# A change to a kernel

A Trainium2 kernel in raw Bass. Each change is traced through the code before it is run; then its result is given, and at the end why.

## The inputs

From the reference program:

~~~python
D_MODEL = 1024
BATCH = 1
SEQ = 256
DEPTH = 2
GRID_W = 64
CTX_LEN = 256
RET_HEADS = 4
RET_DK = 128
RET_DV = 256
RET_CHUNK = 128
RET_GAMMA_EXP0 = 5
NA_HEADS = 8
NA_DH = 64
NA_KH_MAX = 8
NA_KW = 16
FOU_GROUPS = 4
FOU_DG = 128
N_BRANCH = 3
D_FF = 2816
ROPE_BASE = 10000.0
LN_EPS = 1e-6
RET_QK_W = RET_HEADS * RET_DK
RET_V_W = RET_HEADS * RET_DV
NA_W = NA_HEADS * NA_DH
FOU_W = FOU_GROUPS * FOU_DG
SPLIT_SIZES = (RET_QK_W, RET_QK_W, RET_V_W, RET_V_W, NA_W, NA_W, NA_W, FOU_W, N_BRANCH * D_MODEL)
SPLIT_POINTS = tuple(sum(SPLIT_SIZES[:i + 1]) for i in range(len(SPLIT_SIZES) - 1))
D_IN = sum(SPLIT_SIZES)
DEEPNORM_ALPHA = (2 * DEPTH) ** 0.25
DEEPNORM_BETA = (8 * DEPTH) ** -0.25
kernel_name = 'hybrid_retention_natten_fnet_prefix_trunk'
~~~

The reference program's inputs, by name, type and shape:

~~~text
x: float32 [1, 256, 1024]
c: float32 [1, 1024]
ctx: float32 [1, 256, 1024]
c_ctx: float32 [1024]
ada_w: float32 [2, 1024, 9216]
ada_b: float32 [2, 9216]
ln_w: float32 [2, 3, 1024]
ln_b: float32 [2, 3, 1024]
ffa_w1: float32 [2, 1024, 2816]
ffa_w3: float32 [2, 1024, 2816]
ffa_w2: float32 [2, 2816, 1024]
mix_w_in: float32 [2, 1024, 8192]
ret_decay_logit: float32 [2, 2, 4]
ret_gn_w: float32 [2, 1024]
ret_gn_b: float32 [2, 1024]
ret_w_out: float32 [2, 1024, 1024]
na_rpb: float32 [2, 8, 15, 31]
na_w_out: float32 [2, 512, 1024]
fou_w_out: float32 [2, 512, 1024]
mix_w_o: float32 [2, 1024, 1024]
ffb_w1: float32 [2, 1024, 2816]
ffb_w3: float32 [2, 1024, 2816]
ffb_w2: float32 [2, 2816, 1024]
~~~

## The kernel

This version passes the check below. Parts that the changes do not touch are left out, as marked.

~~~python
import itertools
from contextlib import ExitStack
import concourse.bass as bass
from concourse import mybir
F32 = mybir.dt.float32
F32R = mybir.dt.float32r
ALU = mybir.AluOpType
ACT = mybir.ActivationFunctionType
AXX = mybir.AxisListType.X
P = 128
D = 1024
KD = D // P
# ... lines 13 to 33 left out
SUBS = 3 * DEPTH
AR = 2
# ... lines 36 to 54 left out
def plan():
    at, u = {}, 0
    def put(name, n):
        nonlocal u
        at[name] = u
# ... lines 60 to 73 left out
    at["end"] = u
    return at
def trunk(nc, io, out):
# ... lines 77 to 79 left out
    with ctx:
        def sem(name):
            return ctx.enter_context(nc.semaphore(name))
        def sb(name, shape, dt=F32, scope=ctx):
            return scope.enter_context(nc.sbuf_tensor(name, shape, dt))
        ps = ctx.enter_context(nc.psum_tensor("ps", [P, 8, 512], F32))
        adaT = sb("adaT", [P, DEPTH, 72])
        modT = sb("modT", [P, 2, 2, KD, 2])
        ident = sb("ident", [P, P])
# ... lines 89 to 97 left out
        c2 = sb("c2", [P, 2, KD])
        st = sb("st", [P, 2, 2, 12])
# ... lines 100 to 106 left out
        x = sb("x_res", [P, NT, D])
# ... lines 108 to 112 left out
        araw = sb("araw", [P, AR, D])
        acc = sb("acc", [P, 2, D])
        gateB = sb("gateB", [P, 2, D])
        gbias = sb("gbias", [P, D])
        crow = gbias[0:KD, 0:2 * P].rearrange("k (a p) -> k a p", a=2)
        class Scope(ExitStack):
            tag = ""
        with Scope() as s:
            lnw, lnb = sb("lnw", [P, D], scope=s), sb("lnb", [P, D], scope=s)
            tA, tB = sb("tA", [P, 2, D], scope=s), sb("tB", [P, 2, D], scope=s)
            adarow = tA[0:72, 1, 0:2 * P].rearrange("p (l c) -> p l c", l=DEPTH)
            pad = tA[0:NH * RPB_R, 0, 0:DEPTH * TAB].rearrange("p (l c) -> p l c", l=DEPTH)
        with Scope() as s:
            rv = sb("rv", [P, NT, RH * DV], scope=s)
            dist = sb("dist", [P, 4, 2, SEQ], scope=s)
        with Scope() as s:
            fu = sb("fu", [P, FG, TOK], scope=s)
            fA = sb("fA", [P, 2, 2, 2 * P], scope=s)
        with Scope() as s:
            nk = sb("nk", [P, 4, TOK], scope=s)
            nv = sb("nv", [P, NT, NH, P], scope=s)
        with Scope() as s:
            oh = sb("oh", [P, KD, TOK], F32R, scope=s)
            sg = sb("sg", [P, 3, TOK], scope=s)
        sb("low", [P, 6, D])
        with Scope() as ffn:
            g = sb("g", [P, KF, TOK], scope=ffn)
# ... lines 140 to 146 stand in the diff
                kq = sb("kq", [P, 8, TOK], scope=s)
                dec = sb("dec", [P, 2, 4, SEQ], scope=s)
                dec2 = sb("dec2", [P, 2, SEQ], scope=s)
                rp = sb("rp", [P, 2, 4, SEQ], scope=s)
                rq2 = sb("rq2", [P, 2, 2, SEQ], scope=s)
                sb("before_dft", [P, 768], scope=s)
                dft_d = sb("dft_d", [P, 2 * P], scope=s)
                dft_n = sb("dft_n", [P, 2, 2, SEQ], scope=s)
            with Scope() as s:
                stage_m = (sb("stage_h_m", [P, KD, SEQ], F32R, scope=s), sb("stage_l_m", [P, KD, SEQ], F32R, scope=s))
                wo_x = sb("wo_x", [P, RING, 2, UN], F32R, scope=s)
            fh = sb("fh", [P, FG, TOK], F32R, scope=mix)
            fl = sb("fl", [P, FG, TOK], F32R, scope=mix)
            with Scope() as s:
                nq = sb("nq", [P, NH, TOK], scope=s)
            ah = sb("ah", [P, FG, TOK], F32R, scope=mix)
            al = sb("al", [P, FG, TOK], F32R, scope=mix)
            with Scope() as s:
                bias = sb("bias", [P, 4, LT, SEQ], scope=s)
                prob = sb("prob", [P, 4, TOK], scope=s)
                probT = sb("probT", [P, 2, TOK], scope=s)
            with Scope() as s:
                ol = sb("ol", [P, KD, TOK], F32R, scope=s)
# ... lines 170 to 175 left out
        shift_in, scale_in = [[sem(f"{n}{k}") for k in range(KD)] for n in ("shift_in", "scale_in")]
        scale_done = sem("scale_done")
        scale_copied, shift_turned, shift_taken, shift_ctx = [sem(n) for n in ("scale_copied", "shift_turned", "shift_taken", "shift_ctx")]
        lg_abs, lg_exp, lg_ready = sem("lg_abs"), sem("lg_exp"), sem("lg_ready")
        ada_loaded = [sem(f"ada_loaded{i}") for i in range(AR)]
        ada_step, adab_turned, adab_copied, adab_ready = [sem(n) for n in ("ada_step", "adab_turned", "adab_copied", "adab_ready")]
        gbias_in, first_mm, ada_mm, mod_taken, gate_ready, mods_ready = [sem(n) for n in ("gbias_in", "first_mm", "ada_mm", "mod_taken", "gate_ready", "mods_ready")]
# ... lines 183 to 297 left out
        MERGE_ADA = KD + 2
        MERGE_PACE = ((2, 2, 2, 0, 3, 3, 2, 0), (2, 2, 2, 2, 2, 2, 2, 0))
        MERGE_LOADS = ((0, 2, 2, 2, 2, 3, 2, 1), (0, 2, 2, 2, 2, 2, 2, 2))
        ada_ops = list(itertools.accumulate((chunk_streams(s, w) for i in range(-1, SUBS) for s, w in chunks(i) for _ in range(KD)),
                                            initial=0))
        def load_bias(queue, l, h):
            for r in range(ROWS):
                row = (l * NH + h) * RPB_R + 7 - r
                src = bass.AP(tab.tensor, offset=row * TAB, ap=[[1, GRID_W], [TAB, ROWS], [1, GRID_W]])
                part = (r % 2) * GRID_W
                queue.dma_start(bias[part:part + GRID_W, h % 4, r // 2, :].rearrange("p (r c) -> p r c", r=ROWS), src)\
                     .then_inc(bias_in[h % 4], 16)
        block = ctx.enter_context(nc.Block())
        @block.sync
        def _(sp):
            def unit(u, src):
                if u >= RING:
                    sp.wait_ge(w_split, u - RING + 1)
                s = u % RING
                k = src.shape[1]
                sp.dma_start(raw[:, s, :].rearrange("p (k n) -> p k n", k=k), src).then_inc(loaded[s], 16)
            def ada_load(i, n):
                s, w = chunks(i)[n // KD]
                kt, m = n % KD, ada0(i) + n
                if m >= AR:
                    sp.wait_ge(ada_step, ada_ops[m - AR + 1])
                sp.dma_start(araw[:, m % AR, :], io["ada_w"][s // 3, kt * P:(kt + 1) * P, bass.ds((s % 3 * 3 + w) * D, D)])\
                  .then_inc(ada_loaded[m % AR], 16)
            def gate_bias(i):
                if i:
                    sp.wait_ge(gate_ready, gate_halves(i))
                c = (i % 3 * 3 + 2) * D
                sp.dma_start(gbias[:], io["ada_b"][i // 3, c:c + D].partition_broadcast(P)).then_inc(gbias_in, 16)
            def rows(w, c0, n, k0=0, k1=KD):
                return w[k0 * P:k1 * P, bass.ds(c0, n)].rearrange("(k p) n -> p k n", p=P)
# ... lines 333 to 340 stand in the diff
                    sp.wait_ge(g_sum, 5 + 40 * (i // 3 + 1))
                elif i >= 1:
                    sp.wait_ge(x_ready, post0(i))
                sp.dma_start(lnw[:], io["ln_w"][i // 3, i % 3].partition_broadcast(P)).then_inc(ln_in, 16)
                sp.dma_start(lnb[:], io["ln_b"][i // 3, i % 3].partition_broadcast(P)).then_inc(ln_in, 16)
            def ffn(i):
                l, w = i // 3, "ffa" if i % 3 == 0 else "ffb"
                w1, w3, w2 = io[w + "_w1"][l], io[w + "_w3"][l], io[w + "_w2"][l]
                u = AT["w13", i]
                n_ada = KD * len(chunks(i))
                issued = 0
                pace = FFN_ADA if i + 1 < SUBS else LAST_ADA
                for q, (p, lo, hi) in enumerate(ffn_steps(i)):
                    unit(u + 2 * q, rows(w1, p * P, P))
                    upto = min(n_ada, sum(pace[:max(q - 4, 0)]) + AR)
                    for n in range(issued, upto):
                        ada_load(i, n)
                    issued = upto
                    unit(u + 2 * q + 1, rows(w3, p * P, P))
                    if i == 0 and q == 2:
                        for t in range(LT):
                            sp.dma_start(x[:, LT + t, :], io["ctx"][0, t * P:(t + 1) * P, :]).then_inc(ctx_in, 16)
# ... lines 363 to 370 left out
            def mixer(l):
                i = 3 * l + 1
                win = io["mix_w_in"][l]
# ... lines 374 to 377 left out
                for k in range(KD):
                    unit(AT["rv", l] + k, rows(win, C_RV, D, k, k + 1))
# ... lines 380 to 383 left out
                for n in range(AR):
# ... lines 385 to 388 left out
                for j in range(4):
                    unit(AT["nv", l] + j, rows(win, C_NV, 512, 2 * j, 2 * j + 2))
                    if j:
                        ada_load(i, AR + j - 1)
                for n in range(AR + 3, MERGE_ADA):
                    ada_load(i, n)
                for h in range(4, NH):
                    sp.wait_ge(n_max, n0[l] + len(n_items[l]) // 4 * (h // 2 - 2) + 3 + h % 2)
                    load_bias(sp, l, h)
                u = AT["merge", l]
                for mm in range(KD):
# ... lines 400 to 402 left out
                    unit(v + 1, rows(io["ret_w_out"][l], c, P))
                    unit(v + 2, rows(win, c + (C_GT + D), P))
                    unit(v + 3, rows(io["na_fou_w_out"][l], c, P))
                    for n in range(MERGE_LOADS[l][mm]):
                        ada_load(i, MERGE_ADA + sum(MERGE_LOADS[l][:mm]) + n)
                    unit(v + 4, rows(win, c + (C_GT + 2 * D), P))
                for q in range(KD):
                    unit(AT["wo", l] + q, rows(io["mix_w_o"][l], 0, D, q, q + 1))
# ... lines 411 to 415 left out
            sp.wait_ge(x_ready, post0(SUBS - 1) + 1)
            sp.dma_start(out[0, 0:P, :], x[:, 0, :]).then_inc(stored, 16)
            for h in range(2):
                sp.wait_ge(x_ready, post0(SUBS - 1) + 2 + h)
                sp.dma_start(out[0, P:2 * P, h * 512:(h + 1) * 512], x[:, 1, h * 512:(h + 1) * 512]).then_inc(stored, 16)
            sp.wait_ge(stored, 16 * 3)
        @block.scalar
        def _(act):
# ... lines 424 to 533 left out
            def tables(q):
                if HEAD <= q < HEAD + 4:
                    dst, name = ((swap, "k_swap"), (ropeC, "k_rope_c"), (ropeS, "k_rope_s"), (wmask, "k_wmask"))[q - HEAD]
                    act.dma_start(dst[:], io[name]).then_inc(const_in, 16)
                elif HEAD + 4 <= q < HEAD + 4 + DEPTH:
                    l = q - HEAD - 4
                    act.dma_start(gnw[:, l, :], io["ret_gn_w"][l].rearrange("(k p) -> p k", p=P), allow_slow_non_contiguous=True).then_inc(const_in, 16)
                    act.dma_start(gnb[:, l, :], io["ret_gn_b"][l].rearrange("(k p) -> p k", p=P), allow_slow_non_contiguous=True).then_inc(const_in, 16)
                elif q == HEAD + 4 + DEPTH:
                    act.dma_start(lgt[:], io["ret_decay_logit"].rearrange("l d h -> (l d h)").partition_broadcast(P)).then_inc(const_in, 16)
# ... lines 544 to 606 left out
            def mixer(l):
# ... lines 608 to 620 left out
                act.dma_start(dist[:], io["k_dist"]).then_inc(dist_in, 16)
                act.dma_start(dft_d[:], io["k_dft_d"]).then_inc(dft_in, 16)
                act.dma_start(dft_n[:], io["k_dft_n"]).then_inc(dft_in, 16)
# ... lines 624 to 684 left out
            act.sem_inc(g_sig, 3)
            act.dma_start(ident[:], io["k_ident"]).then_inc(ident_in, 16)
            for t in range(LT):
                act.dma_start(x[:, t, :], io["x"][0, t * P:(t + 1) * P, :]).then_inc(x_in, 16)
            act.wait_ge(c_turned, 2)
            A.activation(c2s, ps[:, 5, 0:2 * KD].rearrange("p (a k) -> p a k", a=2), ACT.Sigmoid).then_inc(c_sig, 1)
            for l in range(DEPTH):
                act.dma_start(adarow[:, l, :], io["ada_b"][l].rearrange("(r c) -> r c", c=P)).then_inc(adab_in, 16)
            act.wait_ge(pad_zero, 1)
            for l in range(DEPTH):
                act.dma_start(pad[:, l, 48:48 + RPB_C], io["na_rpb"][l].rearrange("h r c -> (h r) c")).then_inc(pad_in, 16)
# ... lines 696 to 704 left out
        @block.gpsimd
        def _(pool):
# ... lines 707 to 712 left out
            def rstd(which, i, t, done):
                m = mv[:, which, t]
                if not eps_vec(which, i, t):
                    link(G.tensor_scalar(m[:, 1:2], m[:, 1:2], EPS, None, ALU.add))
                ins = G.tensor_tensor(m[:, 2:3], m[:, 1:2], nhalf[:, 0:1], ALU.pow)
                if which == 0 or (i, t) in VEC_TILES:
                    ins.then_inc(done, 1)
                    return
                link(ins)
                link(G.tensor_tensor(m[:, 3:4], m[:, 0:1], m[:, 2:3], ALU.mult))
                G.tensor_scalar(m[:, 3:4], m[:, 3:4], -1.0, None, ALU.mult).then_inc(done, 1)
# ... lines 724 to 737 left out
            for l in range(DEPTH):
# ... lines 739 to 751 left out
                for h in range(NH):
                    pool.wait_ge(bias_in[h % 4], 16 * ROWS * (l * NH // 4 + h // 4 + 1))
                    b = bias[:, h % 4].rearrange("p q (r c) -> p (q r) c", c=GRID_W)
                    G.tensor_tensor(b, b, wmask[:].unsqueeze(1).broadcast_to([P, LT * ROWS, GRID_W]), ALU.add)\
# ... lines 756 to 758 left out
        @block.vector
        def _(dve):
# ... lines 761 to 765 left out
                dve.wait_ge(dve_step, steps[0])
            def f(ap):
                return ap.bitcast(F32)
            def split(u):
                if u >= END:
                    return
                dve.wait_ge(w_rounded, u + 1)
                s = u % RING
                high, low = w_home(u)
                V.tensor_tensor(low, raw[:, s, :], f(high), ALU.subtract).then_inc(w_split, 1)
            def ada(i, n):
                s, w = chunks(i)[n // KD]
                kt, m = n % KD, ada0(i) + n
                dve.wait_ge(ada_loaded[m % AR], 16 * ((m - KD) // AR + 1))
                for st in range(chunk_streams(s, w)):
                    c = c2[:, st, kt:kt + 1]
                    if kt == 0:
                        if m:
                            dve.wait_ge(ada_mm, ada_sums(i) + (0, gate_halves(i + 1) - gate_halves(i), gate_halves(i + 1) - gate_halves(i) + mod_sums(i))[n // KD])
                        ins = V.tensor_scalar(acc[:, st], araw[:, m % AR], c, None, ALU.mult)
                    else:
# ... lines 787 to 802 stand in the diff
                    dve.wait_ge(ada_mm, ada_sums(i) + 2 * st + h + 1)
                    w = slice(h * 512, (h + 1) * 512)
                    V.scalar_tensor_tensor(out=gateB[:, st, w], in0=ps[:, banks[h], :], scalar=float(DV), in1=gbias[:, w], op0=ALU.mult,
                                           op1=ALU.add).then_inc(gate_ready, 1)
            def take_mods(s, w, bank, scale):
                ns = htiles(s) // LT
                c = s % 3 * 3 * KD + w * KD
                y = ps[:, bank, w * 2 * KD:(w + 1) * 2 * KD].rearrange("p (k s) -> p k s", k=KD)
                b = adaT[:, s // 3, c:c + KD].unsqueeze(2).broadcast_to([P, KD, ns])
                V.scalar_tensor_tensor(out=modT[:, s % 2, w, :, 0:ns], in0=y[:, :, 0:ns], scalar=scale, in1=b, op0=ALU.mult,
                                       op1=ALU.add).then_inc(mods_ready, 1)
            def turned_mods(i, w):
                t = i + 1
                ns = htiles(t) // LT
                c = t % 3 * 3 * KD + w * KD
                dve.wait_ge(ada_mm, ada_sums(i + 1) - 1 + w)
                for st in range(ns):
                    b0 = free_bank(i, st)
                    y = ps[:, b0:b0 + 2].rearrange("p a n -> p (a n)").rearrange("p (k n) -> p k n", k=KD)
                    ins = V.tensor_reduce(modT[:, t % 2, w, :, st], y, AXX, ALU.add)
                link(ins)
                m = modT[:, t % 2, w, :, 0:ns]
                b = adaT[:, t // 3, c:c + KD].unsqueeze(2).broadcast_to([P, KD, ns])
                V.tensor_tensor(m, m, b, ALU.add).then_inc(mods_ready, 1)
            def mixer_mods(i, w, st):
# ... lines 828 to 831 left out
                dve.wait_ge(ada_mm, ada_sums(i) + gate_halves(i + 1) - gate_halves(i) + w * ns + st + 1)
                y = ps[:, b0:b0 + 2].rearrange("p a n -> p (a n)").rearrange("p (k n) -> p k n", k=KD)
                V.tensor_reduce(modT[:, t % 2, w, :, st], y, AXX, ALU.add).then_inc(mod_taken, 1)
                if st == ns - 1:
# ... lines 836 to 838 left out
                    V.tensor_tensor(m, m, b, ALU.add).then_inc(mods_ready, 1)
            def stats(src, which, i, t, done):
# ... lines 841 to 843 left out
                moments(which, i, t, done)
            def moments(which, i, t, done):
                ins = V.bn_aggr(mv[:, which, t, 0:2], st[:, which, t % 2, 0:12])
                if eps_vec(which, i, t):
                    link(ins)
                    ins = V.tensor_scalar(mv[:, which, t, 1:2], mv[:, which, t, 1:2], EPS, None, ALU.add)
                ins.then_inc(done, 1)
            def residual_halves(i, t):
                k, a, b = i - 1, tA[:, t % 2], OUT_BANKS[i - 1][t]
                u, n = (AT["wo", k // 3], KD) if k % 3 == 1 else (AT["w2", k], KF)
                for h in range(2):
# ... lines 855 to 859 left out
                    link(V.scalar_tensor_tensor(out=a[:, w], in0=ps[:, b + h, :], scalar=1.0 if k % 3 == 1 else 0.5,
                                                in1=gateB[:, t // LT, w], op0=ALU.mult, op1=ALU.mult))
                    link(V.scalar_tensor_tensor(out=a[:, w], in0=x[:, t, w], scalar=ALPHA, in1=a[:, w], op0=ALU.mult, op1=ALU.add))
# ... lines 863 to 865 left out
            def normalise(i, t):
                dve.wait_ge(pre_rstd, pre0(i) + t + 1)
                dve.wait_ge(pre_norm, pre0(i) + t)
                V.tensor_scalar(tB[:, t % 2], x[:, t], mv[:, 1, t, 0:1], mv[:, 1, t, 2:3], ALU.subtract, ALU.mult).then_inc(pre_norm, 1)
            def modulate(i, t):
# ... lines 871 to 875 left out
                for k in range(KD):
                    ins = V.tensor_scalar(tB[:, t % 2, k * P:(k + 1) * P], y[:, k], modT[:, i % 2, 1, k, s:s + 1],
                                          modT[:, i % 2, 0, k, s:s + 1], ALU.mult, ALU.add)
                ins.then_inc(h_mod_vec, 1)
            def residual(i, t):
# ... lines 881 to 892 left out
                    dve.wait_ge(unit_done, u + n * (1 + t // LT))
                dve.wait_ge(gate_ready, gate_halves(i))
                link(V.scalar_tensor_tensor(out=a, in0=ps[:, b:b + 2].rearrange("p a n -> p (a n)"),
                                            scalar=1.0 if k % 3 == 1 else 0.5, in1=gateB[:, t // LT], op0=ALU.mult, op1=ALU.mult))
                link(V.scalar_tensor_tensor(out=a, in0=x[:, t], scalar=ALPHA, in1=a, op0=ALU.mult, op1=ALU.add))
                stats(a, 0, k, t, post_stat)
            def front(i, t):
                a = tA[:, t % 2]
                dve.wait_ge(post_stat, post0(i - 1) + t + 1)
                link(V.scalar_tensor_tensor(out=a, in0=a, scalar=mv[:, 0, t, 0:1], in1=lnw[:], op0=ALU.subtract, op1=ALU.mult))
                dve.wait_ge(post_rstd, post0(i - 1) + t + 1)
                n = 2 if i == SUBS and t == 1 else 1
                for h in range(n):
                    w = slice(h * D // n, (h + 1) * D // n)
                    V.scalar_tensor_tensor(out=x[:, t, w], in0=a[:, w], scalar=mv[:, 0, t, 2:3], in1=lnb[:, w], op0=ALU.mult,
                                           op1=ALU.add).then_inc(x_ready, 1)
                if i < SUBS and t < htiles(i):
                    dve.wait_ge(x_ready, post0(i - 1) + t + 1)
                    stats(x[:, t], 1, i, t, pre_stat)
            def rest(i, t):
                dve.wait_ge(h_hi, pre0(i) + t + 1)
# ... lines 914 to 927 stand in the diff
                for l in range(DEPTH):
# ... lines 929 to 935 stand in the diff
                modulate(0, 1)
                split(0)
                for t in range(LT):
# ... lines 939 to 948 stand in the diff
                dve.wait_ge(shift_taken, st + 1)
                V.tensor_tensor(m, m, adaT[:, 0, 0:KD], ALU.add).then_inc(shift_ctx if st else mods_ready, 1)
            def begin(i, u):
                if both(i - 1) and i % 3 != 2:
                    residual(i, 2)
                    for j in range(RING):
                        split(u + j)
                    return
                if not both(i - 1):
                    residual(i, 0)
                    residual_halves(i, 1)
                    front(i, 0)
                    front(i, 1)
                if i < SUBS and both(i - 1):
                    normalise(i, 1)
                    residual(i, 2)
                    modulate(i, 1)
                    rest(i, 0)
                    split(u)
                    rest(i, 1)
                    for j in range(1, RING):
# ... lines 970 to 1003 left out
                    if both(i):
                        k0 = q - n
                        if k0 == 4:
                            residual(i + 1, 0)
                        if k0 == 6:
                            residual(i + 1, 1)
                        if k0 == 8:
                            front(i + 1, 0)
                        if k0 == 10:
                            front(i + 1, 1)
                        if k0 == 16:
                            rest(i + 1, 0)
                        if k0 == 18:
                            rest(i + 1, 1)
            def ffn(i):
                u, m = AT["w13", i], ff0(i)
                B, steps = in_banks(i), ffn_steps(i)
                n_ada, n = KD * len(chunks(i)), 0
                pace, gate_step = (FFN_ADA, 12) if i + 1 < SUBS else (LAST_ADA, 9)
                for q, (p, lo, hi) in enumerate(steps):
                    v, j = u + 2 * q, q % 2
# ... lines 1025 to 1030 stand in the diff
                            stats(x[:, 1 + q], 1, 0, 1 + q, pre_stat)
                        if i and q == 0:
                            residual(i, 3)
                        if i and q in (1, 3):
                            front(i, 2 + q // 2)
                        if q == 4:
                            rest(i, 2)
                    if q >= len(steps) - TAIL:
                        stage(i, g, KF, q - (len(steps) - TAIL))
                    split(v + 4)
                    dve.wait_ge(ff_sig, m + q + 1)
                    V.tensor_tensor(sgb, sgb, ps[:, B[2 * j], lo:hi], ALU.mult).then_inc(ff_gate, 1)
                    if htiles(i) == NT and q == 6:
                        rest(i, 3)
                    split(v + 5)
                    dve.wait_ge(ff_gate, m + q + 1)
                    dve.wait_ge(unit_done, v + 2)
                    V.tensor_tensor(g[:, p, lo:hi], sgb, ps[:, B[2 * j + 1], lo:hi], ALU.mult).then_inc(ff_mul, 1)
                    if q == gate_step:
                        for st in range(streams(i)):
                            b0 = free_bank(i, st)
# ... lines 1052 to 1059 left out
            def decay_logs():
                dve.wait_ge(lg_exp, 1)
                link(V.tensor_scalar(small[:, 2], small[:, 1], 2.0, None, ALU.add))
                link(V.reciprocal(small[:, 3], small[:, 2]))
                link(V.tensor_tensor(small[:, 2], small[:, 1], small[:, 3], ALU.mult))
                link(V.tensor_tensor(small[:, 3], small[:, 2], small[:, 2], ALU.mult))
                link(V.tensor_scalar(small[:, 4], small[:, 3], 1.0 / 15, None, ALU.mult))
                for c in (13, 11, 9, 7, 5, 3):
                    link(V.scalar_tensor_tensor(out=small[:, 4], in0=small[:, 4], scalar=1.0 / c, in1=small[:, 3],
                                                op0=ALU.add, op1=ALU.mult))
                link(V.tensor_scalar(small[:, 4], small[:, 4], 1.0, -2.0, ALU.add, ALU.mult))
                link(V.tensor_tensor(small[:, 4], small[:, 4], small[:, 2], ALU.mult))
                V.scalar_tensor_tensor(out=small[:, 5], in0=lgt[:], scalar=0.0, in1=small[:, 4], op0=ALU.min,
                                       op1=ALU.add).then_inc(lg_ready, 1)
                dve.wait_ge(lg_ready, 1)
            def rope(l, j, k, bank):
                t = kq[:, k, 0:SEQ]
                dve.wait_ge(rope_mm, 8 * l + j + 1)
                V.tensor_tensor(rq2[:, j % 2, 0], ps[:, bank, 0:SEQ], ropeS[:], ALU.mult)
                link(V.tensor_tensor(t, t, ropeC[:], ALU.mult))
                V.tensor_tensor(t, t, rq2[:, j % 2, 0], ALU.add).then_inc(rope_done, 1)
            def dec_first(l, h):
                ff_, bb = 2 * l * RH + h, (2 * l + 1) * RH + h
                d = dec[:, h % 2, 0:2]
                link(V.tensor_scalar(d, dist[:, 0], small[:, 5, ff_:ff_ + 1], None, ALU.mult))
                V.scalar_tensor_tensor(out=d, in0=dist[:, 1], scalar=small[:, 5, bb:bb + 1], in1=d, op0=ALU.mult,
                                       op1=ALU.add).then_inc(dec_arg, 1)
# ... lines 1087 to 1090 left out
            def retention(l):
                items, b = r_items[l], r0[l]
                per = len(items) // RH
                def probs(t):
                    h, s = items[t]
                    if t % per == 0:
                        dve.wait_ge(dec_exp, RH * l + h + 1)
                        V.tensor_tensor(dec[:, h % 2, 2:4], dec[:, h % 2, 2:4], dec2[:], ALU.add).then_inc(dec_ready, 1)
# ... lines 1099 to 1104 left out
                    V.scalar_tensor_tensor(out=rp[:, t % 2, 0:n], in0=y, scalar=float(DK ** -0.5), in1=dec[:, h % 2, 0:n],
                                           op0=ALU.mult, op1=ALU.mult).then_inc(r_prob, 1)
                def variance(t):
                    dve.wait_ge(r_var, b + t + 1)
                    V.tensor_scalar(rve[:, t % 4], ps[:, 6, 0:LT], EPS, None, ALU.add).then_inc(r_vare, 1)
                def finish(t):
# ... lines 1111 to 1114 left out
                    for a in range(2):
                        k = 2 * h + a
                        ins = V.scalar_tensor_tensor(out=kq[:, 4 * a + h, w], in0=ps[:, 7, 0:SEQ], scalar=gnw[:, l, k:k + 1],
                                                     in1=kq[:, 4 * a + h, w], op0=ALU.mult, op1=ALU.mult)
                    ins.then_inc(r_taken, 1)
                    dve.wait_ge(r_taken, b + t + 1)
                    for a in range(2):
                        k = 2 * h + a
                        ins = V.scalar_tensor_tensor(out=rgz[:, k, w], in0=kq[:, 4 * a + h, w], scalar=gnb[:, l, k:k + 1],
                                                     in1=rgz[:, k, w], op0=ALU.add, op1=ALU.mult)
# ... lines 1125 to 1137 left out
            def attention(l, N):
                items, b = n_items[l], n0[l]
                per = len(items) // NH
                def invert(t):
# ... lines 1142 to 1144 left out
                    V.tensor_scalar(w, w, nmax[:, t % 3, 3:4], None, ALU.mult).then_inc(n_norm, 1)
                def maximum(t):
# ... lines 1147 to 1149 left out
                    if s == 0:
                        if q == 0:
                            dve.wait_ge(bias_masked, NH * l + h + 1)
                        link(V.tensor_tensor(y[:, 0:SEQ], y[:, 0:SEQ], bias[:, h % 4, q], ALU.add))
                    link(V.tensor_reduce(nmax[:, t % 3, 0:1], y[:, 0:key_n(items[t])], AXX, ALU.max))
                    V.tensor_scalar(nmax[:, t % 3, 1:2], nmax[:, t % 3, 0:1], -1.0, None, ALU.mult).then_inc(n_max, 1)
# ... lines 1156 to 1178 left out
            def mixer(l):
# ... lines 1180 to 1202 left out
                for p in range(4):
                    dve.wait_ge(rg_sig, 4 * l + p + 1)
                    w = rgz[:, 2 * p:2 * p + 2, 0:N]
                    V.tensor_tensor(w, w, rp[:, p % 2].rearrange("p a n -> p (a n)").rearrange("p (a n) -> p a n", a=2)[:, :, 0:N],
                                    ALU.mult).then_inc(rg_silu, 1)
# ... lines 1208 to 1211 left out
                for t in range(NT):
# ... lines 1213 to 1218 left out
                    link(V.tensor_reduce(m, y, AXX, ALU.add))
                    link(V.tensor_scalar(m, m, 1.0 / DV, None, ALU.mult))
# ... lines 1221 to 1251 left out
                for mm in range(KD):
                    v, q = u + 5 * mm, 5 + 40 * l + 5 * mm
                    z = rgz[:, mm, 0:N]
                    def gated(w, out, bank, uu):
                        dve.wait_ge(g_sig, 3 + 24 * l + 3 * mm + w + 1)
                        dve.wait_ge(unit_done, v + uu)
                        V.tensor_tensor(out, sg[:, w, 0:N], ps[:, bank, 0:N], ALU.mult).then_inc(g_sum, 1)
# ... lines 1259 to 1263 left out
                    for n, (w, bank) in enumerate(((1, 3), (2, 4))):
# ... lines 1265 to 1271 left out
                        V.tensor_tensor(z, z, sg[:, w, 0:N], ALU.add).then_inc(g_sum, 1)
# ... lines 1273 to 1280 left out
            dve.sem_inc(ff_mul, 2)
            dve.sem_inc(in_copied, 4)
            dve.sem_inc(g_sum, 5)
            dve.wait_ge(c_sig, 1)
            V.tensor_tensor(c2[:], ps[:, 5, 0:2 * KD].rearrange("p (a k) -> p a k", a=2), c2s, ALU.mult).then_inc(c_silu, 1)
# ... lines 1286 to 1294 left out
        @block.tensor
        def _(pe):
            T = nc.tensor
            def three(out, a, b, start, stop):
                T.matmul(out, a[0], b[0], start=start, stop=False)
                T.matmul(out, a[0], b[1], start=False, stop=False)
                return T.matmul(out, a[1], b[0], start=False, stop=stop)
            def ready(u):
                pe.wait_ge(w_split, u + 1)
            def form_a(u, bank, src, n, kts=KD, row=0, last=True, n0=0, src_at={}):
                s = u % RING
                if row == 0:
                    ready(u)
                for kt in range(kts):
                    if kt in src_at:
                        pe.wait_ge(*src_at[kt])
                    c = (row + kt) * P
                    ins = three(ps[:, bank, n0:n], (wh[:, s, c:c + P], wl[:, s, c:c + P]),
                                (src[0][:, kt, n0:n], src[1][:, kt, n0:n]), kt == 0, kt == kts - 1)
                if last:
                    ins.then_inc(unit_done, 1)
# ... lines 1316 to 1330 stand in the diff
                for h in range(2):
                    T.matmul(ps[:, banks[h], :], mean256[:], acc[:, st, h * 512:(h + 1) * 512], start=True, stop=True).then_inc(ada_mm, 1)
            def ada_mods(i, w, bank):
                pe.wait_ge(ada_step, ada_ops[ada0(i) + (w + (2 if i >= 0 else 1)) * KD])
                for k in range(KD):
                    for st in range(htiles(i + 1) // LT):
                        c = 2 * (w * KD + k) + st
                        ins = T.matmul(ps[:, bank, c:c + 1], acc[:, st, k * P:(k + 1) * P], mean256[:, 0:1], start=True, stop=True)
                ins.then_inc(ada_mm, 1)
            def ada_turns(i, w):
                pe.wait_ge(ada_step, ada_ops[ada0(i) + (w + 2) * KD])
                for st in range(htiles(i + 1) // LT):
                    for k in range(KD):
                        ins = T.transpose(ps[:, free_bank(i, st) + k // 4, (k % 4) * P:(k % 4 + 1) * P], acc[:, st, k * P:(k + 1) * P], ident[:])
                ins.then_inc(ada_mm, 1)
            def mixer_turn(i, w, st):
                pe.wait_ge(ada_step, ada_ops[ada0(i) + (w + 2) * KD])
                before = 4 * (i // 3) + w * (htiles(i + 1) // LT) + st
                if before:
                    pe.wait_ge(mod_taken, before)
                b0 = mod_bank(w, st)
                for k in range(KD):
                    ins = T.transpose(ps[:, b0 + k // 4, (k % 4) * P:(k % 4 + 1) * P], acc[:, st, k * P:(k + 1) * P], ident[:])
                ins.then_inc(ada_mm, 1)
            def turn(i, t):
                b = h_bank(i, t)
                pe.wait_ge(pre_norm, pre0(i) + t + 1)
                for k in range(KD):
                    ins = T.transpose(ps[:, b + k // 4, (k % 4) * P:(k % 4 + 1) * P], tB[:, t % 2, k * P:(k + 1) * P], ident[:])
# ... lines 1360 to 1430 left out
                                    ins.then_inc(y_half, 1)
                        continue
                    for q in range(total - TAIL, total):
                        if t == t0:
                            staged(q)
                        ins = product(q, t, last=q == total - 1)
                        if t > t0:
                            ins.then_inc(unit_done, 1)
                        elif q == total - 1:
                            ins.then_inc(y_tile, 1)
            def ffn(i):
                u, m = AT["w13", i], ff0(i)
                B, src = in_banks(i), (hh, hl)
                gate_step = 12 if i + 1 < SUBS else 9
                if i % 3 == 2 and not both(i - 1):
                    turn(i, 0)
                    turn(i, 1)
                pe.wait_ge(h_lo, pre0(i) + LT)
                for q, (p, lo, hi) in enumerate(ffn_steps(i)):
                    v, j = u + 2 * q, q % 2
                    if hi == TOK and lo == 0:
# ... lines 1452 to 1457 stand in the diff
                        for st in range(streams(i)):
                            b0 = free_bank(i, st)
                            ada_gates(i, st, (b0, b0 + 1))
                    if i + 1 < SUBS and q == 17:
                        pe.wait_ge(gate_ready, gate_halves(i + 1))
                        ada_turns(i, 0)
                    if i + 1 < SUBS and q == 22:
                        pe.wait_ge(mods_ready, 2 * i + 3)
                        ada_turns(i, 1)
                    form_a(v + 1, B[2 * j + 1], src, hi, n0=lo)
                pe.wait_ge(gate_ready, gate_halves(i + 1))
                if i + 1 < SUBS:
                    pe.wait_ge(mods_ready, 2 * (i + 2))
                down(i, AT["w2", i], KF)
            def token_form(u, n, width_, tile_done, order, banks_free, between={}):
                kt_per = UN // width_
                def product(k, t):
                    s = (u + k) % RING
                    for kk in range(kt_per):
                        kt = k * kt_per + kk
                        a = (hh[:, kt, t * P:(t + 1) * P], hl[:, kt, t * P:(t + 1) * P])
# ... lines 1479 to 1503 left out
            def retention(l):
                items, b = r_items[l], r0[l]
                def scores(t):
# ... lines 1507 to 1509 left out
                    for j, kt in enumerate(range(NT) if s == 0 else range(LT, NT)):
                        ins = T.matmul(ps[:, 2 * (t % 2) + j // 2, (j % 2) * SEQ:(j % 2 + 1) * SEQ],
# ... lines 1512 to 1514 left out
                def values(t):
# ... lines 1516 to 1520 left out
                    for a in range(2):
                        for j, kt in enumerate(kts):
                            c = h * DV + a * P
                            ins = T.matmul(ps[:, 4 + t % 2, a * SEQ:(a + 1) * SEQ], rv[:, kt, c:c + P], rp[:, t % 2, j],
                                           start=j == 0, stop=j == len(kts) - 1)
                    ins.then_inc(r_out, 1)
                def variance(t):
# ... lines 1528 to 1530 left out
                    for q in range(LT):
                        for a in range(2):
                            ins = T.matmul(ps[:, 6, q:q + 1], rq2[:, t % 2, a, q * P:(q + 1) * P], mean256[:, 0:1],
                                           start=a == 0, stop=a == 1)
                    ins.then_inc(r_var, 1)
                def spread(t):
# ... lines 1537 to 1539 left out
                    for q in range(LT):
                        ins = T.matmul(ps[:, 7, q * P:(q + 1) * P], rve[:, t % 4, q:q + 1].broadcast_to([P, P]), ident[:],
# ... lines 1542 to 1565 left out
            def attention(l):
                items, b = n_items[l], n0[l]
                per = len(items) // NH
                def scores(t):
# ... lines 1570 to 1573 left out
                    T.matmul(ps[:, SCORE_BANKS[t % 3], 0:key_n(items[t])], nq[:, q_slot(h), c:c + P],
                             nk[:, h // 2, s * SEQ:TOK], start=True, stop=True).then_inc(n_score, 1)
                def turned(t):
# ... lines 1577 to 1579 left out
                    for j in range(key_n(items[t]) // P):
                        w = slice(j * P, (j + 1) * P)
                        ins = T.transpose(ps[:, 2 + t % 2, w], prob[:, t % 4, w], ident[:])
                    ins.then_inc(n_turn, 1)
                def values(t):
# ... lines 1585 to 1591 left out
                    for j, kt in enumerate(kts):
                        ins = T.matmul(ps[:, 4 + pr % 2, c:c + P], nv[:, kt, h], probT[:, t % 2, j * P:(j + 1) * P],
# ... lines 1594 to 1606 left out
            def mixer(l):
# ... lines 1608 to 1616 left out
                for m, slot in enumerate(slots):
# ... lines 1618 to 1623 left out
                    if slot[0] == "rope":
                        _, j, k = slot
                        pe.wait_ge(in_copied, c0 + 3 + KD + j + 1)
                        T.matmul(ps[:, B[m % 4], 0:SEQ], swap[:], kq[:, k, 0:SEQ], start=True, stop=True).then_inc(rope_mm, 1)
# ... lines 1628 to 1642 left out
                token_form(AT["rv", l], KD, D, rv_tile, (1, 2, 0, 3), rv_banks)
# ... lines 1644 to 1648 left out
                for t in range(len(f_items[l]) + 1):
                    if t < len(f_items[l]):
# ... lines 1651 to 1656 left out
                        for a in range(2):
                            c = s * SEQ + a * P
                            ins = T.matmul(ps[:, 4 + t % 2, a * SEQ:(a + 1) * SEQ], fu[:, gr, c:c + P], dft_d[:], start=True, stop=True)
# ... lines 1660 to 1663 left out
                    if t >= 1:
# ... lines 1665 to 1668 left out
                        for a in range(2):
                            for part in range(2):
                                ins = T.matmul(ps[:, 6 + v % 2, 0:SEQ], fA[:, v % 2, a, part * P:(part + 1) * P],
# ... lines 1672 to 1702 left out
                    if mm == 3 and htiles(i + 1) == NT:
                        mixer_turn(i, 0, 1)
                project(l)
            pe.wait_ge(ident_in, 16)
            pe.wait_ge(c_in, 32)
            for a in range(2):
                T.transpose(ps[:, 5, a * KD:(a + 1) * KD], crow[:, a], ident[0:KD, 0:KD]).then_inc(c_turned, 1)
            pe.wait_ge(c_silu, 1)
            for u in range(KD):
                first(u)
                if u == RING - 1:
                    pe.wait_ge(adab_in, 16 * DEPTH)
                    for l in range(DEPTH):
                        T.transpose(ps[:, 6, l * 72:(l + 1) * 72], adarow[:, l, :], ident[0:72, 0:72]).then_inc(adab_turned, 1)
                if u in (5, 6):
                    turn(0, u - 5)
            pe.wait_ge(adab_copied, 1)
            shift_turn(0)
            pe.wait_ge(scale_copied, 1)
            for k in range(KD):
# ... lines 1723 to 1730 stand in the diff
                mixer(l)
                ffn(3 * l + 2)
def constants():
    import numpy as np
    f32 = np.float32
    k = {"k_ident": np.eye(P, dtype=f32)}
    swap = np.zeros((P, P), f32)
    C, S = np.zeros((P, SEQ), f32), np.zeros((P, SEQ), f32)
    pos = np.arange(SEQ)
    q = DK // 4
    freq = (f32(10000.0) ** (-np.arange(q, dtype=f32) / f32(q))).astype(f32)
    for half, p in enumerate((pos // GRID_W, pos % GRID_W)):
        ang = p.astype(f32)[None, :] * freq[:, None]
        for a in range(2):
            rows = slice(half * 2 * q + a * q, half * 2 * q + (a + 1) * q)
            C[rows], S[rows] = np.cos(ang), np.sin(ang)
        for j in range(q):
            m = half * 2 * q + j
            swap[m + q, m] = -1
            swap[m, m + q] = 1
# ... lines 1751 to 1769 left out
_INS = ['x', 'c', 'ctx', 'c_ctx', 'ada_w', 'ada_b', 'ln_w', 'ln_b', 'ffa_w1', 'ffa_w3', 'ffa_w2', 'mix_w_in',
        'ret_decay_logit', 'ret_gn_w', 'ret_gn_b', 'ret_w_out', 'na_rpb', 'mix_w_o',
        'ffb_w1', 'ffb_w3', 'ffb_w2']
def kernel(**inputs):
# ... lines 1774 to 1777 left out
    arrays, io = {}, {}
    both = [("na_fou_w_out", np.concatenate([inputs["na_w_out"], inputs["fou_w_out"]], axis=1))]
    for name, a in [(n, inputs[n]) for n in _INS] + both + list(constants().items()):
        a = np.ascontiguousarray(a)
        arrays[f"in_{name}"] = a
        io[name] = nc.dram_tensor(f"in_{name}", a.shape, mybir.dt.from_np(a.dtype), kind="ExternalInput").ap()
    out = nc.dram_tensor("out_0", (1, SEQ, D), F32, kind="ExternalOutput").ap()
    trunk(nc, io, out)
    r = run_bass_kernel_spmd(nc, [arrays], core_ids=[0])
    return r.results[0]["out_0"]
~~~

## The check

Each version is built for the chip and then run in the instruction-level simulator with its race detector on. The run must end, and the outputs must be finite and agree with the reference within bounds. A version can fail by a data race, a semaphore race, a deadlock, NaN or inf, wrong values, a read of memory that it has not written, or a refusal by the build. The simulator fills memory that was never written with NaN and refuses most reads of bytes that still belong to an earlier tile.

## Change 1, to the kernel above

~~~diff
--- before.py
+++ after.py
@@ -140,7 +140,8 @@
             sgf = sb("sgf", [P, 2, TOK], scope=ffn)
             stage_f = (sb("stage_h_f", [P, TAIL, SEQ], F32R, scope=ffn), sb("stage_l_f", [P, TAIL, SEQ], F32R, scope=ffn))
         with Scope() as s:
-            first_w = sb("first_w", [P, 2, KD, D], scope=s)
+            first_w = sb("first_w", [P, 2 * KD, D], scope=s)
+            SHIFT_AT, SCALE_AT = (7, 8, 9, 10, 12, 13, 14, 15), (0, 1, 2, 3, 4, 5, 6, 11)
         with Scope() as mix:
             rgz = sb("rgz", [P, KD, TOK], scope=mix)
             with Scope() as s:
@@ -333,8 +334,8 @@
             sp.dma_start(crow[:, 0], io["c"].rearrange("a (k p) -> (a k) p", p=P)).then_inc(c_in, 16)
             sp.dma_start(crow[:, 1], io["c_ctx"].rearrange("(k p) -> k p", p=P)).then_inc(c_in, 16)
             for k in range(KD):
-                for w, done in ((0, shift_in[k]), (1, scale_in[k])):
-                    sp.dma_start(first_w[:, w, k, :], io["ada_w"][0, k * P:(k + 1) * P, w * D:(w + 1) * D]).then_inc(done, 16)
+                for w, at, done in ((0, SHIFT_AT[k], shift_in[k]), (1, SCALE_AT[k], scale_in[k])):
+                    sp.dma_start(first_w[:, at, :], io["ada_w"][0, k * P:(k + 1) * P, w * D:(w + 1) * D]).then_inc(done, 16)
             def ln_params(i):
                 if i % 3 == 1:
                     sp.wait_ge(unit_done, AT["wo", i // 3])
@@ -787,16 +788,15 @@
                         dve.wait_ge(ada_step, ada_ops[m - 1] + st + 1)
                         ins = V.scalar_tensor_tensor(out=acc[:, st], in0=araw[:, m % AR], scalar=c, in1=acc[:, st], op0=ALU.mult, op1=ALU.add)
                     ins.then_inc(ada_step, 1)
-            def first_term(n):
+            def first_term(st, n):
                 dve.wait_ge(shift_in[n], 16)
-                for st in range(2):
-                    c = c2[:, st, n:n + 1]
-                    if n == 0:
-                        ins = V.tensor_scalar(acc[:, st], first_w[:, 0, n], c, None, ALU.mult)
-                    else:
-                        dve.wait_ge(ada_step, ada_ops[n - 1] + st + 1)
-                        ins = V.scalar_tensor_tensor(out=acc[:, st], in0=first_w[:, 0, n], scalar=c, in1=acc[:, st], op0=ALU.mult, op1=ALU.add)
-                    ins.then_inc(ada_step, 1)
+                block, c = first_w[:, SHIFT_AT[n]], c2[:, st, n:n + 1]
+                if n == 0:
+                    ins = V.tensor_scalar(acc[:, st], block, c, None, ALU.mult)
+                else:
+                    dve.wait_ge(ada_step, KD * st + n)
+                    ins = V.scalar_tensor_tensor(out=acc[:, st], in0=block, scalar=c, in1=acc[:, st], op0=ALU.mult, op1=ALU.add)
+                ins.then_inc(ada_step, 1)
             def take_gates(i, st, banks):
                 dve.wait_ge(gbias_in, 16 * (i + 1))
                 for h in range(2):
@@ -914,14 +914,14 @@
                 V.tensor_tensor(hl[:, :, t * P:(t + 1) * P], tB[:, t % 2].rearrange("p (k n) -> p k n", k=KD),
                                 f(hh[:, :, t * P:(t + 1) * P]), ALU.subtract).then_inc(h_lo, 1)
             def first_norm():
-                first_term(0)
+                first_term(0, 0)
                 for t in range(LT):
                     dve.wait_ge(x_in, 16 * LT)
                     stats(x[:, t], 1, 0, t, pre_stat)
-                    first_term(1 + t)
+                    first_term(0, 1 + t)
                 normalise(0, 1)
                 for n in range(1 + LT, KD - 1):
-                    first_term(n)
+                    first_term(0, n)
                 dve.wait_ge(adab_turned, DEPTH)
                 V.tensor_copy(adaT[:].rearrange("p l r -> p (l r)"), ps[:, 6, 0:DEPTH * 72]).then_inc(adab_copied, 1)
                 dve.wait_ge(adab_copied, 1)
@@ -929,7 +929,7 @@
                     b = adaT[:, l].rearrange("p (s w k) -> p s w k", w=3, k=KD)[:, :, 1, :]
                     ins = V.tensor_scalar(b, b, 1.0, None, ALU.add)
                 link(ins)
-                first_term(KD - 1)
+                first_term(0, KD - 1)
                 first_shift(0)
                 dve.wait_ge(first_mm, 1)
                 take_mods(0, 1, 0, 1.0)
@@ -939,10 +939,11 @@
                     rest(0, t)
                 for j in range(1, RING):
                     split(j)
-                first_shift(1)
+                for n in range(3):
+                    first_term(1, n)
             def first_shift(st):
                 dve.wait_ge(shift_turned, st + 1)
-                y = ps[:, 6:8].rearrange("p a n -> p (a n)").rearrange("p (k n) -> p k n", k=KD)
+                y = ps[:, 6 - 6 * st:8 - 6 * st].rearrange("p a n -> p (a n)").rearrange("p (k n) -> p k n", k=KD)
                 m = modT[:, 0, 0, :, st]
                 ins = V.tensor_reduce(m, y, AXX, ALU.add)
                 ins.then_inc(shift_taken, 1)
@@ -1025,6 +1026,11 @@
                     sgb = sgf[:, j, lo:hi]
                     if i == 0 and q == HEAD + 8 + DEPTH:
                         decay_logs()
+                    if i == 0 and q < 3:
+                        for k in range(3 + 2 * q, min(5 + 2 * q, KD)):
+                            first_term(1, k)
+                    if i == 0 and q == 3:
+                        first_shift(1)
                     if htiles(i) == NT:
                         if i == 0 and q in (1, 2):
                             dve.wait_ge(ctx_in, 16 * LT)
@@ -1316,15 +1322,13 @@
             def first(u):
                 pe.wait_ge(scale_in[u], 16)
                 for h in range(2):
-                    ins = T.matmul(ps[0:2, h, :], c2[:, :, u], first_w[:, 1, u, h * 512:(h + 1) * 512], start=u == 0, stop=u == KD - 1)
+                    ins = T.matmul(ps[0:2, h, :], c2[:, :, u], first_w[:, SCALE_AT[u], h * 512:(h + 1) * 512], start=u == 0, stop=u == KD - 1)
                 if u == KD - 1:
                     ins.then_inc(scale_done, 1)
             def shift_turn(st):
-                pe.wait_ge(ada_step, ada_ops[KD - 1] + st + 1)
-                if st:
-                    pe.wait_ge(shift_taken, st)
+                pe.wait_ge(ada_step, KD * (st + 1))
                 for k in range(KD):
-                    ins = T.transpose(ps[:, 6 + k // 4, (k % 4) * P:(k % 4 + 1) * P], acc[:, st, k * P:(k + 1) * P], ident[:])
+                    ins = T.transpose(ps[:, 6 - 6 * st + k // 4, (k % 4) * P:(k % 4 + 1) * P], acc[:, st, k * P:(k + 1) * P], ident[:])
                 ins.then_inc(shift_turned, 1)
             def ada_gates(i, st, banks):
                 pe.wait_ge(ada_step, ada_ops[ada0(i) + KD])
@@ -1452,6 +1456,11 @@
                         pe.wait_ge(h_lo, pre0(i + 1))
                     pe.wait_ge(ff_mul, m + q + 1)
                     form_a(v, B[2 * j], src, hi, n0=lo)
+                    if i == 0 and q == 2:
+                        shift_turn(1)
+                        pe.sem_inc(ada_mm, 1)
+                    if i == 0 and q == 5:
+                        pe.wait_ge(shift_taken, 2)
                     if htiles(i) == NT and q in (3, 5):
                         turn(i, 2 + q // 4)
                     if q == gate_step:
@@ -1723,8 +1732,6 @@
                 c = 2 * (KD + k)
                 ins = T.transpose(ps[:, 0, c:c + 2], gateB[0:2, 0, k * P:(k + 1) * P], ident[0:2, 0:2])
             ins.then_inc(first_mm, 1)
-            shift_turn(1)
-            pe.sem_inc(ada_mm, 1)
             pe.wait_ge(mods_ready, 2)
             for l in range(DEPTH):
                 ffn(3 * l)
~~~

### Trace

1. The hunks in order.
- `first_w` changes from `[P, 2, KD, D]` to `[P, 2 * KD, D]`, with placement tuples `SHIFT_AT` and `SCALE_AT`.
- The SP loads of `first_w` use those indices; the semaphores `shift_in[k]` and `scale_in[k]` are unchanged.
- `first_term(st, n)` handles one stream per call; its increments of `ada_step` run through stream 0 first, then stream 1.
- `first_norm` calls stream 0 only, then after the splits runs `first_term(1, n)` for n = 0, 1, 2.
- `first_shift(1)` leaves `first_norm` and reads PSUM banks 0 and 1.
- DVE `ffn(0)` gains `first_term(1, 3..7)` at q = 0, 1, 2 and `first_shift(1)` at q = 3.
- PE: `first` indexes `SCALE_AT`; `shift_turn` waits for `KD * (st + 1)`, loses its `shift_taken` wait, and targets banks 0 and 1 for st = 1.
- PE `ffn(0)` gains `shift_turn(1)` and `pe.sem_inc(ada_mm, 1)` at q = 2, and a `shift_taken` wait at q = 5; both leave the main sequence.

2. Is the new placement a bijection, and do the bytes survive? `SHIFT_AT` gives 7, 8, 9, 10, 12 to 15 and `SCALE_AT` gives 0 to 6 and 11. These are sixteen distinct blocks of 4096 bytes, 65536 in all, as before. The scope aliases `g` at 22 x 2048 = 45056 bytes (KF = D_FF / 128 = 22, TOK = 512), which is blocks 0 to 10. `sgf` takes 4096 bytes, block 11; `stage_f` starts at block 12. The late reads are n = 3 to 7, blocks 10 and 12 to 15. At q = 0 the DVE reads blocks 10 and 12 before its first write of `g`, so whatever order `p` takes, no `g` write precedes a read. The stage blocks are first written from `q >= len(steps) - TAIL`, well past q = 2. Block 11 (scale, n = 7) is read by the PE before the first `form_a`. The placement holds.

3. Do the counts inside the stream-wise sums agree? Stream 0: n = 0 gives `ada_step` 1, n = 1 waits for 1, n = 7 waits for 7 and makes 8. Stream 1: n = 0 makes 9; n = 1 waits for 8 + 1 = 9; n = 7 waits for 15 and makes 16. `shift_turn(0)` waits for 8 and `shift_turn(1)` for 16. In `ffn(0)`, q = 0 covers k = 3, 4; q = 1 covers 5, 6; q = 2 covers `range(7, 8)`. The eight terms are complete, each once.

4. Who else waits on `ada_step`? The order of its counts has changed, so every user matters. On SP, `ada_load` has `if m >= AR: sp.wait_ge(ada_step, ada_ops[m - AR + 1])`. `ada_ops` grows by `chunk_streams` per term, starting with the chunk of i = -1. The removed line waited for `ada_ops[n - 1] + st + 1` with two increments per term, so `ada_ops[j]` is 2j for j up to 8. For the load's base, DVE `ada` uses `16 * ((m - KD) // AR + 1)`, so `ada0(0)` is KD = 8.
With AR = 2, `ada_load(0, 0)` has m = 8 and waits for `ada_ops[7]` = 14. `ada_load(0, 1)` has m = 9 and waits for `ada_ops[8]` = 16.

5. When does SP issue those loads? In SP `ffn(0)` at q = 0: `unit(u + 2 * q, ...)` issues unit 0; then `upto = min(n_ada, sum(pace[:max(q - 4, 0)]) + AR)` is 2, so `ada_load(0, 0)` and `ada_load(0, 1)` follow; only after them comes `unit(u + 2 * q + 1, ...)`, unit 1. The waits sit on the issuing sequencer, so unit 1 is not even issued until `ada_step` reaches 16.

6. Can the DVE reach 16 without unit 1? In `first_norm`, after stream 0 is summed, `ada_step` stands at 8. Then come `split(0)`, the `rest` calls, and `for j in range(1, RING): split(j)`. `split(1)` has `dve.wait_ge(w_rounded, u + 1)`, that is 2, which stands for unit 1 rounded from `raw`; that needs unit 1 to have been loaded. The stream 1 terms, the only source of counts 9 to 16, stand after this loop: `for n in range(3): first_term(1, n)`. The DVE queue is in order, so none can overtake the wait.

7. Does the cycle depend on unseen lines? `w_rounded` is raised in omitted lines, yet it cannot legitimately count unit 1 before SP loads it, and the only printed load of `w13` units is in SP `ffn`. The value of AT["w13", 0] is also omitted; `split(0)` to `split(RING - 1)` in `first_norm`, together with `split(v + 4)` in `ffn`, point to 0. Suppose even that the splits passed: the count would then be 11 after n = 2, and 13 after q = 0's k = 3, 4. SP would still be waiting for 14 at `ada_load(0, 0)`. The DVE at q = 0 then needs `unit_done` of `v + 2`, which is `form_a(v + 1)` on unit u + 1, not yet issued. Both routes close the same circle.

8. Was the circle absent before? The old `first_term(KD - 1)` ran both streams and left `ada_step` at 16 before `split(1)`, so SP was released without unit 1. The stream order and the move of stream 1 past the splits create the cycle.

9. Remaining places, PE side. `shift_turn(1)` at q = 2 waits for 16, which DVE gives at the top of its q = 2; that needs only q = 1 products, so this pair alone would not block. The `ada_mm` increment is a sequencer one, and the PSUM page of the Trainium skill says such an increment is no completion signal. The DVE, however, waits for `shift_turned` 2 in `first_shift(1)` at q = 3 before the first `ada` on `acc`, as far as the printed pacing suggests.

10. Banks 0 and 1: `take_mods(0, 1, 0, 1.0)` reads bank 0 and raises `mods_ready`; the PE waits for `mods_ready` 2 before `ffn(0)`, so the earlier content has been taken. `in_banks(0)` and `h_bank(0, t)` are left out. The wait on `shift_taken` 2 at q = 5 guards `turn(0, 3)`, while the turn at q = 3 stays unjudged. The ACT consumer of `shift_ctx` is also unseen.

11. Weighing. The placement and term counts are sound; the bank questions stay open and lie later in time. The wait of SP for `ada_step` 14, then 16, ahead of unit 1, against the DVE holding at 8 in `split(1)`, depends on no timing. The forecast is that the run stops there on every schedule: SP waits for the DVE, the rounding engine waits for SP's unit 1, and the DVE waits for the rounding.

Verdict before the run: it deadlocks (chance of passing: 4 in 100).

### Result

The version deadlocked.

~~~text
DeadlockException: Deadlock detected!
simulate(): machine quiescent with 59 timeline(s) still parked — deadlock:
  core 0 I-10067: parked on SemWait { wait: SyncWait { sync_type: semaphore, id: 105, ant_name: Some("w_split"), wait_mode: sem_ge_imm, wait_value: Some(2), wait_reg: None }, receive_overhead_ns: 29 }
  core 0 I-10084:
~~~

## Trying a fix

Steps 4 to 6 found it: the parked `w_split` wait for 2 follows from `split(1)` standing before the stream 1 terms while SP wants `ada_step` 14. The message is cut after I-10084. The first two `araw` loads reuse no slot, so they need only a reachable count.

~~~diff
--- before.py
+++ after.py
@@ -322,5 +322,5 @@
                 kt, m = n % KD, ada0(i) + n
                 if m >= AR:
-                    sp.wait_ge(ada_step, ada_ops[m - AR + 1])
+                    sp.wait_ge(ada_step, ada_ops[m - AR + 1] if m >= KD + AR else KD)
                 sp.dma_start(araw[:, m % AR, :], io["ada_w"][s // 3, kt * P:(kt + 1) * P, bass.ds((s % 3 * 3 + w) * D, D)])\
                   .then_inc(ada_loaded[m % AR], 16)
~~~

Loads m = 8 and 9 now wait for 8, which stream 0 supplies before `split(1)`, so unit 1 is issued. The wait still places them after the reads of `crow`, and m = 10 still waits for its slot's user. Increment 9 follows `shift_turned`, hence increment 8. The risks are left-out lines: an `ada` call before q = 3 would wait for `ada_mm` from q = 2, and banks 0 and 1 may be shared with the turn at q = 3. Chance of passing: 73 in 100.

The patched version passed the check.

The run confirms that the hang is gone with the stream order and the new placement kept; the patched version was not run on a chip. The patch cures the circle, since stream 0 reaches 8 without unit 1. The count of 8 is more than the `araw` slots need: SP still holds both loads, and unit 1 behind them, until stream 0 is summed. The run does not show that `crow` needs this wait.

## Why change 1 failed

The rule that decides comes from the code: a wait must not depend on work queued behind something the waiter has yet to issue. The old code met the rule with the same SP line, because both streams were summed before `split(1)`. The guard has a slot to protect only from load 10 on, as the first KD terms read `first_w`. No timing enters, so a chip would hang too (not run).

The trace in hindsight. Steps 4 to 6 decided it, and they hold.

Step 7 inferred the rounding engine's wait and `AT["w13", 0]` from lines left out; the parked wait fits that. Step 10's view of what the q = 5 wait guards, its unjudged turn at q = 3 and its open banks rested on unseen bank helpers. The failing run settles none of these. The patched version has the same PE and bank lines and passed, so the checker found no fault there; for a chip that is not run.

To carry over. When increments of a shared counter are moved later in one engine's queue, recompute every wait on that counter, including prefetch guards on the DMA queue, and check that the waiter does not hold back a load which the moved increments stand behind.
